# A change to a kernel

A Trainium2 kernel in Tile for eight cores. Each change is traced through the code before it is run; then its result is given, and at the end why.

## The reference

~~~python
import math
import jax, jax.numpy as jnp
from jax import lax
import numpy as np
D_MODEL = 1024
BATCH = 1
SEQ = 256
DEPTH = 2
N_SELF = DEPTH // 2
N_CROSS = DEPTH - N_SELF
N_DENSE = (DEPTH + 1) // 2
N_MOE = DEPTH // 2
CONV_WIDTH = 3
N_HEADS = 16
HEAD_DIM = D_MODEL // N_HEADS
BLOCK_Q = 128
D_FF = 2816
D_FF_EXPERT = 2816
N_EXPERTS = 8
TOP_K = 2
RMS_EPS = 1e-6
kernel_name = "yoco_shortconv_stickbreaking_moe"
def rms_norm(x, g):
    xf = x.astype(jnp.float32)
    y = xf * lax.rsqrt(jnp.mean(xf * xf, axis=-1, keepdims=True) + RMS_EPS)
    return (y * g.astype(jnp.float32)).astype(x.dtype)
def swiglu(h, w_gu, w_down):
    gate, up = jnp.split(h @ w_gu, 2, axis=-1)
    return (jax.nn.silu(gate) * up) @ w_down
def short_conv_mixer(h, w_in, conv_w, w_out):
    c_gate, val, b_gate = jnp.split(h @ w_in, 3, axis=-1)
    u = c_gate * val
    conv = lax.conv_general_dilated(
        u, conv_w[:, None, :].astype(u.dtype), window_strides=(1,),
        padding=[(CONV_WIDTH - 1, 0)], dimension_numbers=('NWC', 'WIO', 'NWC'),
        feature_group_count=D_MODEL)
    return (b_gate * conv) @ w_out
def stick_breaking_attention(q, k, v):
    seq = q.shape[1]
    scale = 1.0 / math.sqrt(HEAD_DIM)
    outs = []
    for blk in range(seq // BLOCK_Q):
        t0 = blk * BLOCK_Q
        t1 = t0 + BLOCK_Q
        qb = q[:, t0:t1].astype(jnp.float32)
        kb = k[:, :t1].astype(jnp.float32)
        vb = v[:, :t1]
        z = jnp.einsum('bqhd,bshd->bhqs', qb, kb) * scale
        t_idx = t0 + jnp.arange(BLOCK_Q)[:, None]
        s_idx = jnp.arange(t1)[None, :]
        causal = s_idx < t_idx
        log_1m_beta = jnp.where(causal, jax.nn.log_sigmoid(-z), 0.0)
        suffix = lax.cumsum(log_1m_beta, axis=3, reverse=True) - log_1m_beta
        attn = jnp.where(causal, jnp.exp(jax.nn.log_sigmoid(z) + suffix), 0.0)
        outs.append(jnp.einsum('bhqs,bshd->bqhd', attn.astype(vb.dtype), vb))
    return jnp.concatenate(outs, axis=1)
def moe_swiglu(h, w_router, w_gu, w_down):
    logits = (h @ w_router).astype(jnp.float32)
    top_val, top_idx = lax.top_k(logits, TOP_K)
    top_w = jax.nn.softmax(top_val, axis=-1)
    gates = jnp.sum(jax.nn.one_hot(top_idx, N_EXPERTS, dtype=jnp.float32) * top_w[..., None], axis=1)
    y = jnp.zeros_like(h)
    for e in range(N_EXPERTS):
        y = y + gates[:, e:e + 1].astype(h.dtype) * swiglu(h, w_gu[e], w_down[e])
    return y
def setup_float32(seed: int = 0) -> dict:
    key = jax.random.key(0)
    ks = jax.random.split(key, 16)
    f32 = jnp.float32
    d = D_MODEL
    def nrm(k, shape, fan_in):
        return jax.random.normal(k, shape, f32) * (fan_in ** -0.5)
    def gain(k, shape):
        return 1.0 + 0.02 * jax.random.normal(k, shape, f32)
    return {
        "x": jax.random.normal(ks[0], (BATCH, SEQ, d), f32),
        "g_mix": gain(ks[1], (DEPTH, d)),
        "g_ffn": gain(ks[2], (DEPTH, d)),
        "g_final": gain(ks[3], (d,)),
        "a_w_in": nrm(ks[4], (N_SELF, d, 3 * d), d),
        "a_conv_w": nrm(ks[5], (N_SELF, CONV_WIDTH, d), CONV_WIDTH),
        "a_w_out": nrm(ks[6], (N_SELF, d, d), d),
        "g_kv": gain(ks[7], (d,)),
        "w_kv": nrm(ks[8], (d, 2 * d), d),
        "b_w_q": nrm(ks[9], (N_CROSS, d, d), d),
        "b_w_o": nrm(ks[10], (N_CROSS, d, d), d),
        "ffn_w_gu": nrm(ks[11], (N_DENSE, d, 2 * D_FF), d),
        "ffn_w_down": nrm(ks[12], (N_DENSE, D_FF, d), D_FF),
        "moe_w_router": nrm(ks[13], (N_MOE, d, N_EXPERTS), d),
        "moe_w_gu": nrm(ks[14], (N_MOE, N_EXPERTS, d, 2 * D_FF_EXPERT), d),
        "moe_w_down": nrm(ks[15], (N_MOE, N_EXPERTS, D_FF_EXPERT, d), D_FF_EXPERT),
    }
def reference_float32(x, g_mix, g_ffn, g_final, a_w_in, a_conv_w, a_w_out, g_kv, w_kv,
              b_w_q, b_w_o, ffn_w_gu, ffn_w_down, moe_w_router, moe_w_gu, moe_w_down):
    bsz, seq, d = x.shape
    k_shared = None
    v_shared = None
    for i in range(DEPTH):
        if i < N_SELF:
            h = rms_norm(x, g_mix[i])
            x = x + short_conv_mixer(h, a_w_in[i], a_conv_w[i], a_w_out[i])
        else:
            if i == N_SELF:
                kv = rms_norm(x, g_kv) @ w_kv
                k_shared, v_shared = jnp.split(kv, 2, axis=-1)
                k_shared = k_shared.reshape(bsz, seq, N_HEADS, HEAD_DIM)
                v_shared = v_shared.reshape(bsz, seq, N_HEADS, HEAD_DIM)
            j = i - N_SELF
            h = rms_norm(x, g_mix[i])
            q = (h @ b_w_q[j]).reshape(bsz, seq, N_HEADS, HEAD_DIM)
            o = stick_breaking_attention(q, k_shared, v_shared).reshape(bsz, seq, d)
            x = x + o @ b_w_o[j]
        h = rms_norm(x, g_ffn[i])
        if i % 2 == 0:
            x = x + swiglu(h, ffn_w_gu[i // 2], ffn_w_down[i // 2])
        else:
            m = i // 2
            y = moe_swiglu(h.reshape(bsz * seq, d), moe_w_router[m], moe_w_gu[m], moe_w_down[m])
            x = x + y.reshape(bsz, seq, d)
    return rms_norm(x, g_final)
_drawn_inputs = setup_float32
def setup_float32(seed=0):
    import zlib
    import numpy as np
    out = dict(_drawn_inputs(seed))
    spreads = {}
    factors = {}
    for name, (base, spread) in spreads.items():
        noise = np.random.default_rng([zlib.crc32(name.encode()), seed]).standard_normal(out[name].shape)
        drawn = base * np.exp(spread * noise) if base else spread * noise
        out[name] = __import__('jax').numpy.asarray(drawn.astype(out[name].dtype))
    for name, factor in factors.items():
        out[name] = (out[name] * factor).astype(out[name].dtype)
    return out
def setup_inputs():
    return {k: jnp.asarray(v).astype(jnp.bfloat16) for k, v in setup_float32(0).items()}
def reference(**inputs):
    out = reference_float32(**{k: v.astype(jnp.float32) for k, v in inputs.items()})
    return jax.tree.map(lambda v: v.astype(jnp.bfloat16), out)
~~~

## The kernel

This version passes the check below. Parts that the changes do not touch are left out, as marked.

~~~python
import math
from contextlib import ExitStack
import numpy as np
import concourse.bass as bass
from concourse import mybir
F32 = mybir.dt.float32
BF = mybir.dt.bfloat16
U32 = mybir.dt.uint32
AF = mybir.ActivationFunctionType
ALU = mybir.AluOpType
AX = mybir.AxisListType
CORES = ("core_a", "core_b", "hbm")
G = [list(range(8))]
NEG = -1.0e30
SPC = 16.0
LNEXP = "natural_log_exp_and_others"
def input_shard_spec():
    return {
        "a_w_out": (None, None, CORES),
        "a_conv_w": (None, None, CORES),
        "b_w_q": (None, None, CORES),
        "b_w_o": (None, None, CORES),
        "ffn_w_down": (None, CORES, None),
        "moe_w_router": (None, CORES, None),
        "moe_w_gu": (None, CORES, None, None),
        "moe_w_down": (None, CORES, None, None),
        "g_ffn": (None, CORES),
    }
def kernel(tc, ins, outs):
# ... lines 30 to 47 left out
    ):
        keep = tc.keep_in_program_order
        def table(name):
            tc.keep_in_program_order(nc.scalar.preload_act_table_set(name))
        pid = nc.sync.partition_id()
        bufs = [ap.tile([128, 8, 256], BF, name="recv%d" % i) for i in range(2)]
        strecv = ap.tile([72, 256], F32, name="strecv")
# ... lines 55 to 58 left out
        hops = []
        def half(t, j):
            return t.rearrange("q (i j) -> q j i", j=2)[:, j]
        def psum(name):
            return pp.tile([128, 512], F32, name=name, tag="mm")
        def aux(name):
            return pq.tile([128, 512], F32, name=name, tag="aux", bufs=2)
        stream = []
        def wload(dst, src, ahead=3.3):
# ... lines 68 to 72 left out
            for p, c in reversed(stream):
                if flying + c > ahead:
                    tc.add_manual_dep(d.ins, p.ins.name, sync_dep, reason="pace")
# ... lines 76 to 80 left out
        xt = ap.tile([128, 2, 1024], BF, name="xt", tag="xt")
        nc.sync.dma_start(out=xt[:, 0, :], in_=x[0:128, :])
        nc.scalar.dma_start(out=xt[:, 1, :], in_=x[128:256, :])
        gst = ap.tile([8, 128], BF, name="gst")
        nc.scalar.dma_start(out=gst[:], in_=ins["g_mix"][0].rearrange("(k p) -> k p", p=128))
        gst2 = ap.tile([5, 128], BF, name="gst2")
# ... lines 87 to 89 left out
        onesb = ap.tile([128, 128], BF, name="onesb")
        nc.vector.memset(onesb[:], 1.0)
        ones512 = onesb[:].unsqueeze(1).broadcast_to([128, 4, 128])
        def warm(n):
            d = pq.tile([128, 512], F32, name="warm", tag="warm")
            for _ in range(n):
                tc.keep_in_program_order(
                    nc.tensor.matmul(d[:].rearrange("p (a b) -> p a b", a=4), onesb[:], ones512, start=True, stop=True)
                )
        warm(6)
        win = wp.tile([128, 8, 3, 128], BF, name="win")
# ... lines 101 to 105 left out
        wout = wp.tile([128, 8, 128], BF, name="wout")
        osrc = ins["a_w_out"][0].rearrange("(p k) c -> p k c", p=128)
        wload(wout[:].rearrange("p k c -> p (k c)"), osrc.rearrange("p k c -> p (k c)"))
        wfg = wp.tile([128, 8, 2, 352], BF, name="wfg")
# ... lines 110 to 114 left out
        wfd = wp.tile([128, 3, 1024], BF, name="wfd")
# ... lines 116 to 119 left out
        wkv = wp.tile([128, 8, 2, 128], BF, name="wkv")
        ksrc = ins["w_kv"].rearrange("(p k) (t c) -> p k t c", p=128, t=2)
        wq = wp.tile([128, 8, 128], BF, name="wq")
        qsrc = ins["b_w_q"][0].rearrange("(p k) c -> p k c", p=128)
        wo = wp.tile([128, 8, 128], BF, name="wo")
# ... lines 125 to 131 left out
        mgu = wp.tile([128, 8, 5632], BF, name="mgu")
# ... lines 133 to 140 left out
        mdn = {}
        for g, parts in enumerate(
            ((("md0", 22),), (("md1", 22),), (("win", 12), ("wout", 4), ("wfd", 6)), (("wfd", 6), ("wkv", 8), ("wq", 4), ("wo", 4)))
        ):
            k0 = 0
            for tag, n in parts:
                if (g, tag) == (3, "wfd"):
                    off = 6
                else:
                    off = 0
                    t = wp.tile([128, 12 if tag == "wfd" else n, 256], BF, name="mdn_" + tag, tag=tag)
# ... lines 152 to 163 left out
        def tri(name, dt, fill, keep, base, cm, step, op):
            t = ap.tile([128, 128], dt, name=name)
            nc.gpsimd.memset(t[:], keep)
            nc.gpsimd.affine_select(
                out=t[:], in_=t[:], compare_op=op, fill=fill, base=base, pattern=[[step, 128]], channel_multiplier=cm
            )
            return t
        identb = tri("identb", BF, 0.0, 1.0, 0, 1, -1, ALU.is_equal)
        identf = tri("identf", F32, 0.0, 1.0, 0, 1, -1, ALU.is_equal)
        onesf = ap.tile([128, 128], F32, name="onesf")
        nc.vector.memset(onesf[:], 1.0)
        nones = ap.tile([128, 128], BF, name="nones")
        nc.vector.memset(nones[:], -1.0)
        mean8 = ap.tile([8, 128], F32, name="mean8")
        nc.vector.memset(mean8[:], 1.0 / 1024)
        identz = ap.tile([128, 384], BF, name="identz")
# ... lines 180 to 183 left out
        mask3 = ap.tile([128, 384], BF, name="mask3")
        nc.vector.memset(mask3[:], 0.0)
        utri = tri("utri", BF, 0.0, 1.0, 0, -1, 1, ALU.is_gt)
        iot = ap.tile([128, 256], BF, name="iot")
        nc.gpsimd.iota(iot[:], pattern=[[1, 256]], base=0, channel_multiplier=0, allow_small_or_imprecise_dtypes=True)
        gkq = ap.tile([128, 2, 8], BF, name="gkq")
        wr = ap.tile([128, 8], BF, name="wr")
        gfr = ap.tile([1, 128], BF, name="gfr")
        gfq = ap.tile([32, 1024], BF, name="gfq")
        ecol = ap.tile([128, 1], F32, name="ecol")
        sel = ap.tile([72, 9], F32, name="sel")
# ... lines 195 to 205 left out
        spb = ap.tile([128, 1], F32, name="spb")
        nc.vector.memset(spb[:], math.exp(-SPC))
        eps = ap.tile([128, 1], F32, name="eps")
        nc.vector.memset(eps[:], 1e-6)
        def rstd_of(dst, mean, scale=1.0):
            nc.scalar.activation(dst, mean, AF.Ln, scale=scale, bias=eps[: dst.shape[0], :])
            nc.scalar.activation(dst, dst, AF.Exp, scale=-0.5)
        wl = ap.tile([128, 9], F32, name="wl")
        nc.vector.memset(wl[:], 0.0)
        on9 = ap.tile([128, 9], BF, name="on9")
        nc.vector.memset(on9[:], 0.0)
        nc.vector.memset(on9[:, 8:9], 1.0)
        ssq0 = ap.tile([128, 2], F32, name="ssq0")
        junk = ap.tile([128, 1024], BF, name="junk", tag="ys")
        hT = ap.tile([128, 8, 256], BF, name="hT", tag="b4")
        tps = []
        for j in range(2):
            tp = pp.tile([128, 8, 128], BF, name="tp", tag="mm")
# ... lines 224 to 226 left out
        gps = pq.tile([128, 1024], BF, name="gps", tag="aux", bufs=2)
        nc.tensor.transpose(gps[:, 0:8], gst[:], identb[0:8, 0:8])
        warm(4)
        gv = ap.tile([128, 8], F32, name="gv")
# ... lines 231 to 246 left out
        rs0 = ap.tile([128, 2], F32, name="rs0")
        rstd_of(rs0[:], ssq0[:], 1.0 / 1024)
        dg = ap.tile([128, 2, 128], F32, name="dg", tag="dg")
# ... lines 250 to 252 left out
        for t in range(3):
# ... lines 254 to 257 left out
            if t == 0:
# ... lines 259 to 262 left out
                gps2 = pq.tile([128, 1024], BF, name="gps2", tag="aux", bufs=2)
                nc.tensor.transpose(gps2[:, 0:5], gst2[:], identb[0:5, 0:5])
                gv2 = ap.tile([128, 5], F32, name="gv2")
                nc.scalar.copy(gv2[:], gps2[:, 0:5])
        rbq = ap.tile([128, 256], F32, name="rbq", tag="g1", bufs=2)
        nc.scalar.activation(rbq[:], psb[:, 0:256], AF.Square)
        rb0 = ap.tile([128, 256], F32, name="rb0", tag="rb", bufs=2)
        nc.scalar.copy(rb0[:], psb[:, 0:256])
        t1 = ap.tile([128, 256], F32, name="t1", tag="g1", bufs=2)
        u = ap.tile([128, 258], F32, name="u")
# ... lines 273 to 275 left out
        cv = ap.tile([128, 256], F32, name="cv", tag="u1", bufs=2)
# ... lines 277 to 279 left out
        t3 = ap.tile([128, 256], F32, name="t3", tag="sg", bufs=2)
        nc.vector.tensor_mul(t3[:], pin[2][:, 0:256], rb0[:])
        ym = ap.tile([128, 256], BF, name="ym", tag="mine", bufs=2)
        nc.vector.tensor_mul(ym[:], cv[:], t3[:])
        def send(dst, mine, rows=None, a2a=False, perm=False):
            sem = free_sems.pop(0)
            if perm:
                kw = dict(repeat="R (a b) f -> S (R a) b f", sizes={"b": 8})
            elif a2a:
                kw = dict(rearrange="R p S f -> S p R f")
            elif rows:
                kw = dict(repeat="R p f -> S (R p) f")
            else:
                kw = dict(repeat="R p f -> S p R f")
            cc.remote_dma_broadcast_einops(dst, mine, remote_sem=sem, **kw)
            return sem, dst
        def land(*sent):
            for sem, dst in sent:
                cc.wait_inc(sem, 16, acquire=[dst])
        def recv():
            hops.append(0)
            return bufs[len(hops) % 2]
        def stat_row(name, xT):
            sq = ap.tile([128, 256], BF, name="sq", tag="sq")
            nc.scalar.activation(sq[:], xT, AF.Square)
            p = aux("pst")
            nc.tensor.matmul(p[0:1, 0:256], onesb[:, 0:1], sq[:], start=True, stop=True)
            st = ap.tile([9, 256], F32, name=name, tag="st", bufs=2)[0:1, :]
            nc.scalar.copy(st, p[0:1, 0:256])
            return st
        def bcast_rstd(name, lhsT, st):
            p = aux("pbc")
            nc.tensor.matmul(p[:, 0:256], lhsT, st, start=True, stop=True)
            rb = ap.tile([128, 256], F32, name=name, tag="rb", bufs=2)
            rstd_of(rb[:], p[:, 0:256])
            return rb
# ... lines 316 to 333 left out
        x1g = ap.tile([128, 256], BF, name="x1g", tag="mine", bufs=2)
# ... lines 335 to 339 left out
        x1T = ap.tile([128, 256], F32, name="x1T", tag="xT", bufs=2)
# ... lines 341 to 344 left out
        with tc.issue_after(x1i.ins):
            e16 = ap.tile([128, 16], F32, name="e16")
            nc.vector.tensor_reduce(e16[:], identf[:].rearrange("p (r m) -> p m r", r=8), AX.X, ALU.add)
            selj = ap.tile([128, 2, 32], BF, name="selj")
# ... lines 349 to 351 left out
            rmask = ap.tile([128, 8], F32, name="rmask")
            nc.vector.tensor_scalar(rmask[:], iot[:, 0:8], ecol[:], None, ALU.is_equal)
        aT = ap.tile([128, 3, 256], BF, name="aT", tag="aT")
        for m in range(3):
            c0, c1 = m * 128, min(352, m * 128 + 128)
            w = c1 - c0
            pg = psum("pg")
            for k in range(8):
                nc.tensor.matmul(pg[:w, 0:256], wfg[:, k, 0, c0:c1], h1[:, k, :], start=(k == 0), stop=(k == 7))
            pu = psum("pu")
            for k in range(8):
                nc.tensor.matmul(pu[:w, 0:256], wfg[:, k, 1, c0:c1], h1[:, k, :], start=(k == 0), stop=(k == 7))
# ... lines 364 to 366 left out
            g1 = ap.tile([128, 256], F32, name="g1", tag="g1", bufs=2)
            sg = ap.tile([128, 256], F32, name="sg", tag="sg", bufs=2)
            u1 = ap.tile([128, 256], F32, name="u1", tag="u1", bufs=2)
# ... lines 370 to 373 left out
        dpart = ap.tile([128, 8, 256], BF, name="dpart", tag="b4")
        for m2 in range(4):
            p = psum("pd")
            for i in range(2):
                m = m2 * 2 + i
                for k in range(3):
                    w = 96 if k == 2 else 128
                    nc.tensor.matmul(
                        p[:, i * 256 : (i + 1) * 256],
# ... lines 383 to 386 left out
                    )
            dst = dpart[:, 2 * m2 : 2 * m2 + 2, :].rearrange("p a b -> p (a b)")
            if m2 % 2 == 0:
                nc.vector.tensor_copy(dst, p[:])
            elif m2 == 3:
                nc.vector.tensor_copy(dst[:, 0:224], p[:, 0:224])
                nc.scalar.copy(dst[:, 224:512], p[:, 224:512])
            else:
                nc.scalar.copy(dst, p[:])
        table(LNEXP)
        dall = recv()
        sent = send(dall[:], dpart[:], a2a=True)
        warm(9)
        gkf = ap.tile([128, 2, 8], F32, name="gkf")
        keep(nc.vector.tensor_scalar_mul(gkf[:, 0], gkq[:, 0], 1.0))
# ... lines 402 to 405 left out
        keep(nc.vector.tensor_scalar_mul(wl[:, 0:8], wr[:], gv2[:, 4:5]))
        p = psum("px2")
        nc.tensor.matmul(p[:, 0:256], identf[:], x1T[:], start=True, stop=False)
        land(sent)
        for k in range(8):
            nc.tensor.matmul(p[:, 0:256], identb[:], dall[:, k, :], start=False, stop=(k == 7))
        x2b = ap.tile([128, 256], BF, name="x2b", tag="mine", bufs=2)
        nc.vector.tensor_copy(x2b[:], p[:, 0:256])
        h2, s2 = recv(), strecv[0:8, :]
        sent = send(h2[:], x2b[:], perm=True)
        warm(3)
        st2 = stat_row("st2", p[:, 0:256])
        x2T = ap.tile([128, 256], F32, name="x2T", tag="xT", bufs=2)
        nc.vector.tensor_copy(x2T[:], p[:, 0:256])
        sent_st = send(s2, st2, 1)
        pgf = aux("pgf")
        nc.tensor.matmul(pgf[:, 0:128], onesb[0:1, :], gfr[:], start=True, stop=True)
        gf1 = ap.tile([128, 128], BF, name="gf1")
        nc.scalar.copy(gf1[:], pgf[:, 0:128])
        warm(4)
        land(sent, sent_st)
        za = [psum("z0"), psum("z1")]
        for z in za:
            nc.tensor.matmul(z[:, 0:384], identb[:], mask3[:], start=True, stop=False)
        pk = psum("pk")
        for k in range(8):
            nc.tensor.matmul(pk[:, 0:256], wkv[:, k, 0, :], h2[:, k, :], start=(k == 0), stop=(k == 7))
        rb2 = bcast_rstd("rb2", mean8[:], s2)
        kT = ap.tile([128, 256], BF, name="kT")
        nc.vector.tensor_mul(kT[:], pk[:, 0:256], rb2[:])
        pqr = psum("pqr")
        for k in range(8):
            nc.tensor.matmul(pqr[:, 0:256], wq[:, k, :], h2[:, k, :], start=(k == 0), stop=(k == 7))
        qT = ap.tile([128, 256], BF, name="qT")
        nc.vector.tensor_mul(qT[:], pqr[:, 0:256], rb2[:])
        for h in range(2):
            sl = slice(h * 64, h * 64 + 64)
            z = za[h]
            nc.tensor.matmul(z[:, 0:256], kT[sl, 0:128], qT[sl, :], start=False, stop=False)
            zl = nc.tensor.matmul(z[:, 256:384], kT[sl, 128:256], qT[sl, 128:256], start=False, stop=True)
        ptk = aux("ptk")
        for j in range(2):
            nc.tensor.matmul(
                ptk[:, j : j + 1], s2[:, j * 128 : (j + 1) * 128], mean8[:, 0:1], start=True, stop=True
            )
        pv = psum("pv")
        with tc.issue_after(zl.ins):
            for j in range(2):
                for k in range(8):
# ... lines 455 to 460 left out
                    )
            warm(3)
        sps = []
        for h in range(2):
            ab = ap.tile([128, 384], F32, name="ab", tag="ab", bufs=2)
            nc.vector.tensor_scalar_min(ab[:], za[h][:, 0:384], SPC)
            sps.append(ab)
        for ab in sps:
            keep(nc.scalar.activation(ab[:], ab[:], AF.Exp))
        for ab in sps:
            keep(nc.scalar.activation(ab[:], ab[:], AF.Ln, scale=math.exp(-SPC), bias=spb[:]))
        rt2 = ap.tile([128, 2], F32, name="rt2")
        rstd_of(rt2[:], ptk[:, 0:2])
        for h in range(2):
            sp = ap.tile([128, 384], BF, name="sp", tag="sp", bufs=2)
            nc.vector.scalar_tensor_tensor(sp[:], za[h][:, 0:384], SPC, sps[h][:], ALU.max, ALU.add)
            sps[h] = sp
        vv = ap.tile([128, 2, 128], BF, name="vv")
        for j in range(2):
            nc.vector.tensor_scalar_mul(vv[:, j, :], pv[:, j * 128 : (j + 1) * 128], rt2[:, j : j + 1])
        po = [aux("poh"), aux("poh")]
        omine = ap.tile([128, 256], BF, name="omine", tag="mine", bufs=2)
        ats = []
        for h in range(2):
            z, sp = za[h], sps[h]
            nc.tensor.matmul(z[:, 0:256], ntri[:], sp[:, 0:256], start=False, stop=True, skip_group_check=True)
            nc.tensor.matmul(z[:, 128:256], nones[:], sp[:, 256:384], start=False, stop=True, skip_group_check=True)
            nc.tensor.matmul(z[:, 256:384], ntri[:], sp[:, 256:384], start=False, stop=True, skip_group_check=True)
            at = ap.tile([128, 384], BF, name="at", tag="at", bufs=2)
            nc.scalar.activation(at[:], z[:, 0:384], AF.Exp)
            ats.append(at)
        for h in range(2):
            sl = slice(h * 64, h * 64 + 64)
            nc.tensor.matmul(po[0][sl, 0:128], vv[:, 0, sl], ats[h][:, 0:128], start=True, stop=True)
            nc.tensor.matmul(po[1][sl, 0:128], vv[:, 0, sl], ats[h][:, 128:256], start=True, stop=False)
            pol = nc.tensor.matmul(po[1][sl, 0:128], vv[:, 1, sl], ats[h][:, 256:384], start=False, stop=True)
        nc.scalar.copy(omine[:, 0:128], po[0][:, 0:128])
        nc.vector.tensor_copy(omine[:, 128:256], po[1][:, 0:128])
        oall = recv()
        sent = send(oall[:], omine[:], perm=True)
        p = psum("pwo")
        nc.tensor.matmul(p[:, 0:256], identf[:], x2T[:], start=True, stop=False)
        pt = [psum("pwt") for _ in range(2)]
        for j in range(2):
            nc.tensor.matmul(pt[j][:, 0:128], half(x2T[:], j), identf[:], start=True, stop=False)
        with tc.issue_after(pol.ins):
            warm(10)
        land(sent)
        for k in range(8):
            nc.tensor.matmul(p[:, 0:256], wo[:, k, :], oall[:, k, :], start=False, stop=(k == 7))
        x3T = ap.tile([128, 256], F32, name="x3T", tag="sg", bufs=2)
        nc.vector.tensor_copy(x3T[:], p[:, 0:256])
        sq3 = ap.tile([128, 256], BF, name="sq3", tag="sq")
        nc.scalar.activation(sq3[:], p[:, 0:256], AF.Square)
        pl = aux("pl")
        for j in range(2):
            for k in range(8):
                keep(nc.tensor.matmul(pt[j][:, 0:128], half(oall[:, k], j), wo[:, k, :], start=False, stop=(k == 7)))
            if j == 0:
                keep(nc.tensor.matmul(pl[0:9, 0:256], wl[:], x3T[:], start=True, stop=False))
        x3g = ap.tile([128, 2, 128], BF, name="x3g", tag="mine", bufs=2)
        x3t = ap.tile([128, 256], F32, name="x3t")
        for j in range(2):
            nc.vector.tensor_mul(x3g[:, j, :], pt[j][:, 0:128], gf1[:])
        nc.tensor.matmul(pl[0:9, 0:256], on9[:], sq3[:], start=False, stop=True)
        st3 = ap.tile([9, 256], F32, name="st3", tag="st", bufs=2)
        st3i = nc.scalar.copy(st3[:], pl[0:9, 0:256])
        for j in range(2):
            with tc.issue_after(st3i.ins):
                nc.scalar.copy(x3t[:, j * 128 : (j + 1) * 128], pt[j][:, 0:128])
        x3m = ap.tile([128, 4, 2, 2, 128], BF, name="x3m", tag="x3m")
        for r in range(8):
            nc.gpsimd.tensor_scalar(
                x3m[:, r // 2, :, r % 2, :],
                x3t[:].rearrange("p (j d) -> p j d", j=2),
# ... lines 536 to 541 left out
        sent = send(h3[:], x3g[:].rearrange("p j d -> p (j d)"))
        warm(7)
        land(sent_st, sent)
        pr = aux("pr")
        for j in range(2):
            nc.tensor.matmul(pr[:, j * 16 : j * 16 + 9], half(s3, j), sel_l, start=True, stop=True)
        warm(4)
        m8 = ap.tile([128, 2, 8], F32, name="m8")
        i8 = ap.tile([128, 2, 8], U32, name="i8")
# ... lines 551 to 554 left out
        rt3 = ap.tile([128, 2], F32, name="rt3")
        rstd_of(rt3[:], pr[:, 0:32].rearrange("p (j e) -> p j e", j=2)[:, :, 8])
        eq = ap.tile([128, 2, 2], F32, name="eq")
        nc.vector.tensor_scalar(eq[:], i8[:, :, 0:2], ecol[:], None, ALU.is_equal)
        selb = ap.tile([128, 2], BF, name="selb")
        nc.vector.tensor_add(selb[:], eq[:, :, 0], eq[:, :, 1])
        ppos = aux("ppos")
        nc.tensor.matmul(ppos[:, 2:3], onesb[:], selb[:, 0:1], start=True, stop=False)
        nc.tensor.matmul(ppos[:, 2:3], onesb[:], selb[:, 1:2], start=False, stop=True)
        nc.tensor.matmul(ppos[:, 0:1], utri[:], selb[:, 0:1], start=True, stop=True)
        nc.tensor.matmul(ppos[:, 1:2], utri[:], selb[:, 1:2], start=True, stop=False)
        nc.tensor.matmul(ppos[:, 1:2], onesb[:], selb[:, 0:1], start=False, stop=True)
        warm(4)
        cnti = ap.tile([1, 2], mybir.dt.int32, name="cnti")
        nc.vector.tensor_scalar(cnti[:, 0:1], ppos[0:1, 2:3], 64.0, None, ALU.max)
        n_pe = nc.tensor.value_load(cnti[0:1, 0:1], min_val=64, max_val=256)
        sr = [nc.tensor.shape_register(i) for i in range(3)]
        ms = [nc.tensor.move_shape([sr[0]], [[(1, n_pe)]])]
        n_ac = nc.scalar.value_load(cnti[0:1, 0:1], min_val=64, max_val=256)
        sra = [nc.scalar.shape_register(i) for i in range(3)]
        past = (n_ac - 1) >> 7
        msa = [
            nc.scalar.move_shape([sra[0]], [[(1, n_ac), (256, 2)]]),
            nc.scalar.move_shape([sra[1]], [[(1, past * 127 + 1), (128, 2)]]),
            nc.scalar.move_shape([sra[2]], [[(1, past * 255 + 1)]]),
        ]
        rsel = ap.tile([128, 2], F32, name="rsel")
        nc.vector.tensor_mul(rsel[:], rt3[:], selb[:])
        Pm = ap.tile([128, 2, 256], BF, name="Pm", tag="ab", bufs=2)
        for j in range(2):
            pm = nc.vector.tensor_scalar(
                Pm[:, j, :], iot[:], ppos[:, j : j + 1], rsel[:, j : j + 1], ALU.is_equal, ALU.mult
            )
        with tc.issue_after(pm.ins):
            n_dv = nc.vector.value_load(cnti[0:1, 0:1], min_val=64, max_val=256)
            srd = [nc.vector.shape_register(i) for i in range(2)]
            msd = nc.vector.move_shape(srd, [[(1, n_dv)], [(1, n_dv), (256, 2)]])
        def dcopy(i, out, in_):
            d = nc.vector.tensor_copy(out.shape_from_register(srd[i]), in_.shape_from_register(srd[i]))
            tc.add_manual_dep(d.ins, msd.ins.name, nosync, reason="shape")
            return d
        def dact(out, in_, func, i=0):
            d = nc.scalar.activation(out.shape_from_register(sra[i]), in_.shape_from_register(sra[i]), func)
            tc.add_manual_dep(d.ins, msa[i].ins.name, nosync, reason="shape")
            return d
        def dmm(i, out, lhsT, rhs, **kw):
            d = nc.tensor.matmul(out.shape_from_register(sr[i]), lhsT, rhs.shape_from_register(sr[i]), **kw)
            tc.add_manual_dep(d.ins, ms[i].ins.name, nosync, reason="shape")
            return d
        hs = ap.tile([128, 8, 256], BF, name="hs", tag="xt")
        for r2 in range(4):
            pgt = psum("pgt")
            for r in range(2):
                for j in range(2):
                    dmm(
                        0,
                        pgt[:, r * 256 : (r + 1) * 256],
# ... lines 612 to 615 left out
                    )
            dst = hs[:, r2 * 2 : r2 * 2 + 2, :].rearrange("p a b -> p (a b)")
            if r2 % 2 == 0:
                hsv = dcopy(1, dst, pgt[:])
            else:
                hsa = dact(dst, pgt[:], AF.Copy)
        with tc.issue_after(hsv.ins), tc.issue_after(hsa.ins):
            pos = ap.tile([128, 2], F32, name="pos")
            nc.vector.tensor_copy(pos[:], ppos[:, 0:2])
            dd = ap.tile([128, 2], F32, name="dd")
            nc.vector.tensor_sub(dd[:], m8[:, :, 1], m8[:, :, 0])
            nc.vector.tensor_mul(dd[:], dd[:], rt3[:])
            ex = ap.tile([128, 2], F32, name="ex")
            nc.scalar.activation(ex[:], dd[:], AF.Exp)
            w1 = ap.tile([128, 2], F32, name="w1")
            nc.vector.tensor_scalar_add(w1[:], ex[:], 1.0)
            nc.vector.reciprocal(w1[:], w1[:])
            w2 = ap.tile([128, 2], F32, name="w2")
            nc.vector.tensor_mul(w2[:], ex[:], w1[:])
            gate = ap.tile([128, 2], F32, name="gate")
# ... lines 636 to 638 left out
            PG = ap.tile([128, 2, 256], BF, name="PG", tag="ab", bufs=2)
# ... lines 640 to 644 left out
        ea = wp.tile([128, 22, 256], BF, name="ea", tag="wfg")
        sgs, ups = [], []
        for i in range(2):
            sgs.append(ap.tile([128, 512], BF, name="sgm", tag="sg", bufs=2))
            ups.append(ap.tile([128, 512], BF, name="upm", tag="g1", bufs=2))
            keep(nc.gpsimd.memset(sgs[i][:], 0.0))
            keep(nc.gpsimd.memset(ups[i][:], 0.0))
        for mm in range(0, 22, 2):
            pg = psum("pg")
            pu = psum("pu")
            for i in range(2):
                m = mm + i
                for p, o in ((pg, 0), (pu, 2816)):
                    for k in range(8):
                        last = dmm(
                            0,
                            p[:, i * 256 : (i + 1) * 256],
                            mgu[:, k, o + m * 128 : o + (m + 1) * 128],
                            hs[:, k, :],
                            start=(k == 0),
                            stop=(k == 7),
                        )
            sg, up = sgs[mm // 2 % 2], ups[mm // 2 % 2]
            dact(sg[:], pg[:], AF.Silu)
            dcopy(1, up[:], pu[:])
            nc.vector.tensor_mul(ea[:, mm : mm + 2, :].rearrange("p a b -> p (a b)"), up[:], sg[:])
        with tc.issue_after(last.ins):
            past_pe = (n_pe - 1) >> 7
            ms.append(nc.tensor.move_shape([sr[1]], [[(1, past_pe * 255 + 1)]]))
            ms.append(nc.tensor.move_shape([sr[2]], [[(1, past_pe * 127 + 1)]]))
        PGT = ap.tile([128, 2, 256], BF, name="PGT")
        table(LNEXP)
        yT = ap.tile([128, 8, 256], BF, name="yT", tag="b4")
        keep(nc.gpsimd.memset(yT[:], 0.0))
        ys = ap.tile([128, 2, 1024], BF, name="ys", tag="ys")
        yp = ap.tile([128, 4, 512], BF, name="yp", tag="xt")
        KT = 18
        py = {}
        def down(g, k0, k1, end=22):
            for k in range(k0, k1):
                for i in range(2):
                    db = g * 2 + i
                    if k == 0:
                        py[db] = psum("py")
                    keep(
                        dmm(
                            0,
                            py[db][:, 0:256],
                            mdn[g, k][:, i * 128 : i * 128 + 128],
                            ea[:, k, :],
                            start=(k == 0),
                            stop=(k == end - 1),
                        )
                    )
                    if k == end - 1:
                        dcopy(0, yT[:, db, :], py[db][:, 0:256])
        def turn(g):
            tp = pq.tile([128, 2, 128], BF, name="tpy", tag="aux", bufs=2)
            tq = pq.tile([128, 2, 128], F32, name="tqy", tag="aux", bufs=2)
            for i in range(2):
                keep(nc.tensor.transpose(tp[:, i, :], yT[:, g * 2 + i, 0:128], identb[:]))
            for i in range(2):
                keep(dmm(2, tq[:, i, :], yT[:, g * 2 + i, 128:256], identb[:], start=True, stop=True))
            gs = slice(g * 256, g * 256 + 256)
            nc.vector.tensor_copy(ys[:, 0, gs], tp[:].rearrange("p a b -> p (a b)"))
            dact(ys[:, 1, gs], tq[:].rearrange("p a b -> p (a b)"), AF.Copy, 1)
        def turn_gates():
            pgT = pq.tile([128, 1024], BF, name="pgT", tag="warm")
            for h in range(2):
                for j in range(2):
                    keep(
                        nc.tensor.transpose(
                            pgT[:, h * 256 + j * 128 : h * 256 + (j + 1) * 128],
                            PG[:, j, h * 128 : (h + 1) * 128],
                            identb[:],
                        )
                    )
            nc.scalar.copy(PGT[:].rearrange("p a b -> p (a b)"), pgT[:, 0:512])
        def open3():
            ps = []
            for j in range(2):
                p = psum("pc")[:, 0:256]
                keep(nc.tensor.matmul(p, identb[:], x3m[:, 3, j].rearrange("p h c -> p (h c)"), start=True, stop=True))
                ps.append(p)
            return ps
        def combine(g, parts=None):
            gs = slice(g * 256, g * 256 + 256)
            if g < 3:
                whole = psum("pc")
                parts = [whole[:, 0:256], whole[:, 256:512]]
            for j in range(2):
                p = parts[j]
                ts = slice(j * 128, j * 128 + 128)
                keep(
                    nc.tensor.matmul(p, PGT[:, 0, ts], ys[:, 0, gs], start=(g < 3), stop=True, skip_group_check=True)
                )
                keep(dmm(1, p, PGT[:, 1, ts], ys[:, 1, gs], start=False, stop=True, skip_group_check=True))
            if g == 3:
                nc.vector.tensor_copy(yp[:, g, 0:256], parts[0])
                nc.scalar.copy(yp[:, g, 256:512], parts[1])
            else:
                nc.vector.tensor_tensor(yp[:, g, :], whole[:], x3m[:, g].rearrange("p j h c -> p (j h c)"), ALU.add)
        tick = ap.tile([1, 1], F32, name="tick")
        yr = recv()[:].rearrange("p a b -> p (a b)")
        sent = []
        def deliver(g0, g1, behind=None):
            dst = yr[:, g0 * 512 : g1 * 512]
            sem = free_sems.pop(0)
            src = yp[:, g0:g1, :].rearrange("p g f -> p (g f)")
            with ExitStack() as after:
                if behind is not None:
                    gate_op = keep(nc.gpsimd.memset(tick[:], 0.0))
                    tc.add_manual_dep(gate_op.ins, behind.ins.name, sync_dep, reason="order")
                    after.enter_context(tc.issue_after(gate_op.ins))
                cc.remote_dma_broadcast_einops(dst, src, remote_sem=sem, rearrange="R (S p) f -> S (R p) f")
            sent.append((sem, dst))
        eat = []
        eg = ap.tile([128, 22 - KT, 256], BF, name="eg")
        def turn_acts():
            tpe = pq.tile([128, 2, 128 * (22 - KT)], BF, name="tpe", tag="warm")
            for h in range(2):
                for k in range(KT, 22):
                    o = (k - KT) * 128
                    keep(nc.tensor.transpose(tpe[:, h, o : o + 128], ea[:, k, h * 128 : (h + 1) * 128], identb[:]))
            for h in range(2):
                t = ap.tile([128, 128 * (22 - KT)], BF, name="eat", tag="ab", bufs=2)
                (nc.scalar.copy if h else nc.vector.tensor_copy)(t[:], tpe[:, h])
                eat.append(t)
        def gather_acts():
            for m in range(0, 22 - KT, 2):
                pe = psum("pe")
                for i in range(2):
                    o = (m + i) * 128
                    p = pe[:, i * 256 : i * 256 + 256]
                    keep(
                        nc.tensor.matmul(
                            p, eat[0][:, o : o + 128], PGT[:, 0, :], start=True, stop=True, skip_group_check=True
                        )
                    )
                    keep(
                        dmm(
                            1, p, eat[1][:, o : o + 128], PGT[:, 1, :], start=False, stop=True, skip_group_check=True
                        )
                    )
                (nc.scalar.copy if m else nc.vector.tensor_copy)(
                    eg[:, m : m + 2, :].rearrange("p a b -> p (a b)"), pe[:]
                )
        def down_tokens(k0, k1, parts):
            for k in range(k0, k1):
                for j in range(2):
                    keep(
                        nc.tensor.matmul(
                            parts[j],
                            eg[:, k - KT, j * 128 : (j + 1) * 128],
                            mdn[3, k],
                            start=False,
                            stop=True,
                            skip_group_check=True,
                        )
                    )
        down(0, 0, 22)
        down(1, 0, 6)
        turn_gates()
        down(1, 6, 8)
        turn(0)
        down(1, 8, 16)
        combine(0)
        down(1, 16, 22)
        down(2, 0, 8)
        turn(1)
        turn_acts()
        down(2, 8, 16)
        combine(1)
        deliver(0, 2, stream[-5][0])
        gather_acts()
        down(2, 16, 22)
        down(3, 0, 8, KT)
        turn(2)
        down(3, 8, 14, KT)
        combine(2)
        deliver(2, 3)
        down(3, 14, KT, KT)
        last_parts = open3()
        down_tokens(KT, 20, last_parts)
        turn(3)
        down_tokens(20, 22, last_parts)
        combine(3, last_parts)
        deliver(3, 4)
        ssq = ap.tile([32, 3], F32, name="ssq")
        junk4 = ap.tile([32, 512], BF, name="junk4", tag="g1", bufs=2)
        xq = ap.tile([32, 1024], F32, name="xq", tag="x3m")
        px = [psum("px4")]
        def gather(g):
            b, o = (px[0], g * 256) if g < 2 else (px[g - 1], 0)
            for j in range(2):
                c = g * 512 + j * 256
                keep(
                    nc.tensor.matmul(
                        b[0:32, o : o + 256], selj[:, j, :], yr[:, c : c + 256], start=(j == 0), stop=(j == 1)
                    )
                )
        def scaled(i, o, n):
            keep(nc.scalar.activation(junk4[:, 0:n], px[i][0:32, 0:n], AF.Square, accum_out=ssq[:, i : i + 1]))
            keep(nc.vector.tensor_mul(xq[:, o : o + n], px[i][0:32, 0:n], gfq[:, o : o + n]))
        land(sent[0])
        gather(0)
        gather(1)
        px += [psum("px4") for _ in range(2)]
        scaled(0, 0, 512)
        land(sent[1])
        gather(2)
        keep(nc.scalar.activation(junk4[:, 0:256], px[1][0:32, 0:256], AF.Square, accum_out=ssq[:, 1:2]))
        base = ap.tile([32, 1], F32, name="base")
        keep(nc.vector.tensor_add(base[:], ssq[:, 0:1], ssq[:, 1:2]))
        keep(nc.vector.tensor_scalar(base[:], base[:], 1.0 / 1024, 1e-6, ALU.mult, ALU.add))
        keep(nc.vector.tensor_mul(xq[:, 512:768], px[1][0:32, 0:256], gfq[:, 512:768]))
        warm(1)
        land(sent[2])
        gather(3)
        scaled(2, 768, 256)
        rf = ap.tile([32, 1], F32, name="rf")
        nc.scalar.activation(rf[:], ssq[:, 2:3], AF.Ln, scale=1.0 / 1024, bias=base[:])
        nc.scalar.activation(rf[:], rf[:], AF.Exp, scale=-0.5)
        ob = ap.tile([32, 1024], BF, name="ob", tag="b4")
        fr = recv()
        sf = []
        for g in range(4):
            gs = slice(g * 256, g * 256 + 256)
            keep(nc.vector.tensor_scalar_mul(ob[:, gs], xq[:, gs], rf[:]))
            sf.append(send(fr[g * 32 : g * 32 + 32], ob[:, gs]))
        for g in range(4):
            land(sf[g])
            (nc.scalar if g % 2 else nc.sync).dma_start(
                out=out[0].rearrange("(r t) (g c) -> g t r c", t=32, c=256)[g], in_=fr[g * 32 : g * 32 + 32]
            )
~~~

## The check

Each version is built for the chip and then run in the instruction-level simulator with its race detector on. The run must end, and the outputs must be finite and agree with the reference within bounds. A version can fail by a data race, a semaphore race, a deadlock, NaN or inf, wrong values, a read of memory that it has not written, or a refusal by the build. The simulator fills memory that was never written with NaN and refuses most reads of bytes that still belong to an earlier tile. Tile gives a tile its slot at its first write; tiles of one tag take their slots in the order in which the code first writes them, while other ready work may be reordered; a deadlock over slots is found when the kernel is built.

## Change 1, to the kernel above

~~~diff
--- before.py
+++ after.py
@@ -568,15 +568,16 @@
         cnti = ap.tile([1, 2], mybir.dt.int32, name="cnti")
         nc.vector.tensor_scalar(cnti[:, 0:1], ppos[0:1, 2:3], 64.0, None, ALU.max)
         n_pe = nc.tensor.value_load(cnti[0:1, 0:1], min_val=64, max_val=256)
-        sr = [nc.tensor.shape_register(i) for i in range(3)]
+        sr = [nc.tensor.shape_register(i) for i in range(4)]
         ms = [nc.tensor.move_shape([sr[0]], [[(1, n_pe)]])]
         n_ac = nc.scalar.value_load(cnti[0:1, 0:1], min_val=64, max_val=256)
-        sra = [nc.scalar.shape_register(i) for i in range(3)]
+        sra = [nc.scalar.shape_register(i) for i in range(4)]
         past = (n_ac - 1) >> 7
         msa = [
             nc.scalar.move_shape([sra[0]], [[(1, n_ac), (256, 2)]]),
             nc.scalar.move_shape([sra[1]], [[(1, past * 127 + 1), (128, 2)]]),
             nc.scalar.move_shape([sra[2]], [[(1, past * 255 + 1)]]),
+            nc.scalar.move_shape([sra[3]], [[(1, past * 127 + 1)]]),
         ]
         rsel = ap.tile([128, 2], F32, name="rsel")
         nc.vector.tensor_mul(rsel[:], rt3[:], selb[:])
@@ -672,13 +673,15 @@
             past_pe = (n_pe - 1) >> 7
             ms.append(nc.tensor.move_shape([sr[1]], [[(1, past_pe * 255 + 1)]]))
             ms.append(nc.tensor.move_shape([sr[2]], [[(1, past_pe * 127 + 1)]]))
+            many = (n_pe + 176) >> 8
+            ms.append(nc.tensor.move_shape([sr[3]], [[(1, 128 - many * 127)]]))
         PGT = ap.tile([128, 2, 256], BF, name="PGT")
         table(LNEXP)
         yT = ap.tile([128, 8, 256], BF, name="yT", tag="b4")
         keep(nc.gpsimd.memset(yT[:], 0.0))
         ys = ap.tile([128, 2, 1024], BF, name="ys", tag="ys")
         yp = ap.tile([128, 4, 512], BF, name="yp", tag="xt")
-        KT = 18
+        KS, KT = 16, 20
         py = {}
         def down(g, k0, k1, end=22):
             for k in range(k0, k1):
@@ -758,50 +761,81 @@
                     after.enter_context(tc.issue_after(gate_op.ins))
                 cc.remote_dma_broadcast_einops(dst, src, remote_sem=sem, rearrange="R (S p) f -> S (R p) f")
             sent.append((sem, dst))
-        eat = []
-        eg = ap.tile([128, 22 - KT, 256], BF, name="eg")
-        def turn_acts():
-            tpe = pq.tile([128, 2, 128 * (22 - KT)], BF, name="tpe", tag="warm")
-            for h in range(2):
-                for k in range(KT, 22):
-                    o = (k - KT) * 128
-                    keep(nc.tensor.transpose(tpe[:, h, o : o + 128], ea[:, k, h * 128 : (h + 1) * 128], identb[:]))
-            for h in range(2):
-                t = ap.tile([128, 128 * (22 - KT)], BF, name="eat", tag="ab", bufs=2)
-                (nc.scalar.copy if h else nc.vector.tensor_copy)(t[:], tpe[:, h])
-                eat.append(t)
-        def gather_acts():
-            for m in range(0, 22 - KT, 2):
-                pe = psum("pe")
+        def down_slots(k0, k1):
+            for k in range(k0, k1):
                 for i in range(2):
-                    o = (m + i) * 128
-                    p = pe[:, i * 256 : i * 256 + 256]
+                    cs = slice(i * 128, i * 128 + 128)
                     keep(
                         nc.tensor.matmul(
-                            p, eat[0][:, o : o + 128], PGT[:, 0, :], start=True, stop=True, skip_group_check=True
+                            rows3[i][:, 0:128],
+                            ea[:, k, 0:128],
+                            mdn[3, k][:, cs],
+                            start=(k == KS),
+                            stop=True,
+                            skip_group_check=True,
                         )
                     )
                     keep(
                         dmm(
-                            1, p, eat[1][:, o : o + 128], PGT[:, 1, :], start=False, stop=True, skip_group_check=True
-                        )
-                    )
-                (nc.scalar.copy if m else nc.vector.tensor_copy)(
-                    eg[:, m : m + 2, :].rearrange("p a b -> p (a b)"), pe[:]
-                )
-        def down_tokens(k0, k1, parts):
-            for k in range(k0, k1):
-                for j in range(2):
-                    keep(
-                        nc.tensor.matmul(
-                            parts[j],
-                            eg[:, k - KT, j * 128 : (j + 1) * 128],
-                            mdn[3, k],
-                            start=False,
+                            2,
+                            rows3[i][:, 128:256],
+                            ea[:, k, 128:256],
+                            mdn[3, k][:, cs],
+                            start=(k == KS),
                             stop=True,
                             skip_group_check=True,
                         )
                     )
+        def turn_last():
+            for i in range(2):
+                for h in range(2):
+                    hs_ = slice(h * 128, h * 128 + 128)
+                    args = rows3[i][:, hs_], yT[:, 6 + i, hs_], identb[:]
+                    kw = dict(start=False, stop=True, skip_group_check=True)
+                    keep(dmm(2, *args, **kw) if h else nc.tensor.matmul(*args, **kw))
+        def rows_out():
+            for h in range(2):
+                for i in range(2):
+                    dst = ys[:, h, 768 + i * 128 : 896 + i * 128]
+                    src = rows3[i][:, h * 128 : h * 128 + 128]
+                    if h:
+                        dact(dst, src, AF.Copy, 3)
+                    else:
+                        (nc.scalar.copy if i else nc.vector.tensor_copy)(dst, src)
+        eat = []
+        eg = ap.tile([128, 2, 256], BF, name="eg")
+        def turn_acts():
+            tpe = pq.tile([128, 2, 128], BF, name="tpe", tag="aux", bufs=2)
+            tqe = pq.tile([128, 2, 128], F32, name="tqe", tag="aux", bufs=2)
+            for k in range(2):
+                keep(nc.tensor.transpose(tpe[:, k, :], ea[:, KT + k, 0:128], identb[:]))
+            for k in range(2):
+                keep(dmm(2, tqe[:, k, :], ea[:, KT + k, 128:256], identb[:], start=True, stop=True))
+            for h in range(2):
+                eat.append(ap.tile([128, 256], BF, name="eat", tag="ab", bufs=2))
+            keep(nc.gpsimd.memset(eat[1][:], 0.0))
+            nc.vector.tensor_copy(eat[0][:], tpe[:].rearrange("p k f -> p (k f)"))
+            dact(eat[1][:], tqe[:].rearrange("p k f -> p (k f)"), AF.Copy, 1)
+        def gather_acts():
+            pe = psum("pe")
+            for i in range(2):
+                p = pe[:, i * 256 : i * 256 + 256]
+                cs = slice(i * 128, i * 128 + 128)
+                kw = dict(stop=True, skip_group_check=True)
+                keep(nc.tensor.matmul(p, eat[0][:, cs], PGT[:, 0, :], start=True, **kw))
+                keep(dmm(1, p, eat[1][:, cs], PGT[:, 1, :], start=False, **kw))
+            nc.scalar.copy(eg[:].rearrange("p a b -> p (a b)"), pe[:])
+        def down_tokens(k, parts):
+            for j in range(2):
+                lhs = eg[:, k - KT, j * 128 : (j + 1) * 128]
+                keep(nc.tensor.matmul(parts[j], lhs, mdn[3, k], start=False, stop=True, skip_group_check=True))
+        def brisk():
+            d = pq.tile([128, 512], F32, name="brisk", tag="warm")
+            keep(dmm(3, d[:, 0:128], onesb[:], onesb[:], start=True, stop=True))
+        def down_brisk(g, k0, k1, end=22):
+            for k in range(k0, k1, 2):
+                down(g, k, k + 2, end)
+                brisk()
         down(0, 0, 22)
         down(1, 0, 6)
         turn_gates()
@@ -817,17 +851,20 @@
         combine(1)
         deliver(0, 2, stream[-5][0])
         gather_acts()
-        down(2, 16, 22)
-        down(3, 0, 8, KT)
+        down_brisk(2, 16, 22)
+        down_brisk(3, 0, 8, KS)
         turn(2)
-        down(3, 8, 14, KT)
+        down_brisk(3, 8, 14, KS)
         combine(2)
         deliver(2, 3)
-        down(3, 14, KT, KT)
+        down_brisk(3, 14, KS, KS)
         last_parts = open3()
-        down_tokens(KT, 20, last_parts)
-        turn(3)
-        down_tokens(20, 22, last_parts)
+        rows3 = [aux("rows3") for _ in range(2)]
+        down_slots(KS, KT)
+        turn_last()
+        rows_out()
+        for k in range(KT, 22):
+            down_tokens(k, last_parts)
         combine(3, last_parts)
         deliver(3, 4)
         ssq = ap.tile([32, 3], F32, name="ssq")
~~~

### Trace

1. Hunks in order.
 a. `sr` grows to 4 registers and `sra` to 4; `msa[3]` holds one dimension of `past * 127 + 1`.
 b. `ms[3]` holds `128 - many * 127`; `KS, KT = 16, 20` replaces `KT = 18`.
 c. `down_slots`, `turn_last` and `rows_out` are new. They use two PSUM tiles `rows3` (tag `aux`, one bank each), `yT` blocks 6 and 7, and `ys[:, :, 768:1024]`.
 d. `turn_acts` moves from tag `warm` to two `aux` tiles; `eg` shrinks to two chunks; `gather_acts` uses one bank; `down_tokens` takes one k.
 e. `brisk` and `down_brisk` write a scratch tile of tag `warm`.
 f. The tail schedule puts `down_slots(16, 20)`, `turn_last` and `rows_out` where `turn(3)` was, before `down_tokens` and `combine(3)`. No remote semaphore changes.

2. Shape values. n is 64 to 256. `past` is 0 for n up to 128 and 1 above, so `msa[3]` is 1 or 128. `many = (n_pe + 176) >> 8` is 0 at n = 64 and 79, 1 at 80, and 432 >> 8 = 1 at 256, so `ms[3]` is 128 or 1. Neither reaches 0 or passes 128. The append order gives `ms[1]`, `ms[2]`, `ms[3]` for `sr[1]`, `sr[2]`, `sr[3]`, which matches the index in `dmm`. The builder's register limit is not printed; nothing shown says four is too many.

3. `turn_acts`. Are all bytes that it reads written? `ea[:, 20:22]` comes from `tensor_mul` over both full 256-slot halves, and `sgs`/`ups` were zero-filled by `memset`, so `ea` is complete. `tqe[:, k, 0:1]` or `tqe[:, k, 0:128]` is written by `dmm(2)`. `dact(..., 1)` reads two runs of 1 or 128 at step 128, exactly those columns. The rest of `eat[1]` is zero by `keep(nc.gpsimd.memset(eat[1][:], 0.0))`, on SBUF, which GpSimd may write. Closed by that memset.

4. Slots of `ab`. The two slots last held `Pm` and `PG`. `eat[1]` is first written before `eat[0]`. `Pm` was last read in the building of `hs`, and `PG` in `turn_gates()`, both emitted earlier. Neither release waits on `eat`, so no circle forms. For `aux`, `turn(1)`'s pair is evacuated by its copies before `tpe`/`tqe`, theirs before `turn(2)`, and `turn(2)`'s before `rows3`. Each pair has its readers directly in the code.

5. `gather_acts`. For i = 0, the start matmul covers columns 0:256 of `pe`, then `dmm(1)` adds 1 or 256 columns. For i = 1, start clears the bank's bits, but the i = 0 sum is already finished and its data stays. The sequence is sound because each group ends before the next start. With n at most 128, `PGT[:, 1]` selects no slot, so the one added column contributes zero.

6. `brisk`. The last reader of tag `warm` before it is the `nc.scalar.copy` to `PGT`. Later `brisk` tiles and the final `warm(1)` have only TensorE writers. `onesb` is written at the start. `down_brisk` steps 16..21, 0..7, 8..13, 14..15 in pairs with no gap or overlap, and `k == end - 1 = 15` fires the `dcopy` of blocks 6 and 7.

7. `down_slots`, by hand, for i = 0, whose bank is `rows3[0]`. At k = 16:
 - the static matmul on `[:, 0:128]` has `start=(k == KS)` true. It clears the bank's written bits, writes the chunk-16 product and sets the bits of columns 0:128;
 - `dmm(2)` on `[:, 128:256]` also has `start=(k == KS)` true. It writes 1 or 128 columns of the same bank.
Does the second start disturb the first sum? The Trainium skill's PSUM page states that a first matmul clears the bits, not the data, over the whole 2 KiB bank in every quadrant written, and that two open groups in one bank × quadrant cannot both use it. Both outputs span all 128 partitions, and one `rows3` tile is one 512-column fp32 bank. So after this instruction the bits of columns 0:128 are clear, while their chunk-16 sum is still open.

8. At k = 17 the static matmul has `start=False`. Columns 0:128 have clear bits, so it overwrites: the chunk-16 product is gone. It then sets the bits. The `dmm` at columns 128:256 finds set bits and adds properly. At k = 18 and 19 both halves add, with no further start. i = 1 goes the same way in `rows3[1]`. Order does not rescue this: the calls are wrapped in `keep`, and matmuls execute in program order on TensorE.

9. Does anything later restore it? `turn_last` uses `start=False` and adds the transposed `yT` blocks 6 and 7, which hold chunks 0 to 15 only. `down_tokens` adds chunks 20 and 21. Chunks 17, 18, 19 are in `rows3`. Chunk 16 for slots 0..127 therefore never enters output columns 768..1023 of the local block order. `skip_group_check=True` sets aside a check; it writes no bits. The other openings in the kernel avoid this: `za` is opened once over `0:384`, and `open3` takes a bank per part.

10. Remaining places. `turn_last` reads `yT[:, 6 + i, 128:256]`, zeroed by the `yT` memset and then filled by `dcopy`. `rows_out` with `dact(..., 3)` writes column 768 and column 896 when `past` is 0; `combine`'s `dmm(1)` then reads only column 768 of `ys[:, 1]`, which is written. VectorE and ScalarE both read the bank of `rows3[0]`, and Tile serializes two engines on one bank. The `rows3` and `mdn[3, k]` names exist before the calls. No unwritten read and no race appears.

11. Size of the loss. One of 22 chunks is missing, so the error is about sqrt(1/22) = 0.21 of the expert output, for a quarter of the channels and nearly all selected tokens. With unit-variance layers the residual variance is near 2.5 and the MoE variance near 0.2, so the error is about 5 to 6 % of the output scale there, and about 3 % overall. That is far above bf16 rounding. The bounds themselves are not printed.

12. Weighing. The double start in one bank is met on every schedule and every n, with finite values and no error raised, since `skip_group_check=True` sets the check aside and the simulator follows the written bits. Nothing earlier in the trace stops the run. The version is forecast to finish with wrong values; the remaining doubt is a check loose enough to miss a few per cent.

Verdict before the run: it gives wrong values (chance of passing: 13 in 100).

### Result

The version gave wrong values.

~~~text
AssertionError: relative error 2.862923e-02 > 2e-2
assert 0.028629227179814126 < 0.02
~~~

## Trying a fix

Steps 7 to 9 found the fault: the relative error 2.862923e-02 over 2e-2 is chunk 16 lost from `rows3`. A repair must leave one start per bank; the first-issued static matmul keeps it, so the `dmm` of `down_slots` has to drop its own.

~~~diff
--- before.py
+++ after.py
@@ -782,5 +782,5 @@
                             ea[:, k, 128:256],
                             mdn[3, k][:, cs],
-                            start=(k == KS),
+                            start=False,
                             stop=True,
                             skip_group_check=True,
~~~

The static start at k = 16 clears the whole bank, so the `dmm` finds clear bits in its columns and overwrites, then adds from k = 17; columns 0:128 keep their bits. Program order on TensorE holds this sequence. The risk is a second fault hidden behind the values, such as a column of `rows_out` or a rounding loss, but the size of the error fits one missing chunk. Chance of passing: 90 in 100.

The patched version passed the check.

The run confirms that with one `start` argument changed the values come within the bound; the patched version was not run on a chip. The patch cures the fault and gives up no overlap and no part of the change. "A repair must leave one start per bank" is too strong: two starts in a bank are sound once the first group is finished, as in `gather_acts`, and a bank for each column group would satisfy the rule too, though that asks for four banks and the tag `aux` has two slots (not run). No other printed place needs mending.

## Why change 1 failed

By the Trainium skill's PSUM page, two groups open at once in one bank and quadrant cannot both start. Before the change, `down` gave each `py[db]` its own bank, and `open3` gave one to each part. The rule comes from the skill page, which reports it measured on trn2, so a chip would return the same wrong sums without an error (not run).

The trace in hindsight. The forecast was right, and by the real cause. Steps 7 and 8 decided it and hold, and the run of the patched version bears them out. Recounted: `many` is 0 at n = 79 (255 >> 8) and 1 at 80; `ms[3]` is 128 or 1; sqrt(1/22) is 0.213. Step 11's "about 3 % overall" rested on guessed variances and still came close. The failing result settles step 12's doubt about a loose check. Step 2's doubt about four shape registers is settled as well, since the version was built and ran to a comparison.

To carry over. When one PSUM tile is split into column groups that accumulate in interleaved order, check that no matmul with `start=True` is issued in that bank and quadrant while another group's sum is still open; such a start makes the other group's next matmul overwrite its partial sum.
